# A change to a kernel

A Trainium2 kernel in Tile. Each change is traced through the code before it is run; then its result is given, and at the end why.

## The inputs

From the reference program:

~~~python
D_MODEL = 1024
BATCH = 1
SEQ = 512
DEPTH = 2
MIX_A = D_MODEL // 2
RET_HEADS = 4
RET_HEAD_DIM = (D_MODEL - MIX_A) // RET_HEADS
RET_WIDTH = RET_HEADS * RET_HEAD_DIM
IN_COLS = 2 * MIX_A + 4 * RET_WIDTH
CONV_WIDTH = 31
RET_CHUNK = 128
ROPE_BASE = 10000.0
S5_GROUP = 16
S5_GROUPS = D_MODEL // S5_GROUP
S5_STATE = 64
D_FF = 4 * D_MODEL
N_EVEN = (DEPTH + 1) // 2
N_ODD = DEPTH // 2
EPS = 1e-6
kernel_name = "hybrid_conv_retention_s5_adaln_encoder"
_drawn_inputs = setup_inputs
def setup_inputs(seed: int = 0) -> dict:
    key = jax.random.key(seed)
    ks = jax.random.split(key, 32)
    f32 = jnp.float32
    def nrm(k, shape, scale):
        return jax.random.normal(k, shape, f32) * scale
    P, G, Cg = S5_STATE, S5_GROUPS, S5_GROUP
    return {
        "x": nrm(ks[0], (BATCH, SEQ, D_MODEL), 1.0),
        "c": nrm(ks[1], (BATCH, D_MODEL), 1.0),
        "norm_g": 1.0 + nrm(ks[2], (DEPTH, 2, D_MODEL), 0.05),
        "ada_w": nrm(ks[3], (DEPTH, D_MODEL, 6 * D_MODEL), 0.5 * D_MODEL ** -0.5),
        "ada_b": nrm(ks[4], (DEPTH, 6 * D_MODEL), 0.02),
        "w_in": nrm(ks[5], (N_EVEN, D_MODEL, IN_COLS), D_MODEL ** -0.5),
        "conv_w": nrm(ks[6], (N_EVEN, CONV_WIDTH, MIX_A), CONV_WIDTH ** -0.5),
        "conv_b": nrm(ks[7], (N_EVEN, MIX_A), 0.02),
        "cln_g": 1.0 + nrm(ks[8], (N_EVEN, MIX_A), 0.05),
        "cln_b": nrm(ks[9], (N_EVEN, MIX_A), 0.02),
        "w_out": nrm(ks[10], (N_EVEN, MIX_A + RET_WIDTH, D_MODEL), (MIX_A + RET_WIDTH) ** -0.5),
        "s5_lam_re": -0.5 + nrm(ks[11], (N_ODD, 2, G, P), 0.01),
        "s5_lam_im": math.pi * jnp.arange(P, dtype=f32) + nrm(ks[12], (N_ODD, 2, G, P), 0.01),
        "s5_log_step": jax.random.uniform(ks[13], (N_ODD, 2, G), f32,
                                          math.log(1e-3), math.log(1e-1)),
        "s5_b_re": nrm(ks[14], (N_ODD, 2, G, P, Cg), (2 * Cg) ** -0.5),
        "s5_b_im": nrm(ks[15], (N_ODD, 2, G, P, Cg), (2 * Cg) ** -0.5),
        "s5_c_re": nrm(ks[16], (N_ODD, 2, G, Cg, P), 0.5),
        "s5_c_im": nrm(ks[17], (N_ODD, 2, G, Cg, P), 0.5),
        "s5_d": nrm(ks[18], (N_ODD, D_MODEL), 1.0),
        "w_glu_a": nrm(ks[19], (N_ODD, D_MODEL, D_MODEL), D_MODEL ** -0.5),
        "w_glu_b": nrm(ks[20], (N_ODD, D_MODEL, D_MODEL), D_MODEL ** -0.5),
        "w_fc1": nrm(ks[21], (DEPTH, D_MODEL, D_FF), D_MODEL ** -0.5),
        "w_fc2": nrm(ks[22], (DEPTH, D_FF, D_MODEL), D_FF ** -0.5),
        "norm_f": 1.0 + nrm(ks[23], (D_MODEL,), 0.05),
    }
def setup_inputs(seed=0):
    import zlib
    import numpy as np
    out = dict(_drawn_inputs(seed))
    spreads = {}
    factors = {'conv_b': 8.0,
     'cln_g': 7.474,
     'cln_b': 27.933,
     's5_lam_re': 200.0,
     's5_lam_im': 27.128,
     's5_log_step': 37.392,
     's5_b_re': 37.008,
     's5_b_im': 36.624,
     's5_c_re': 35.352,
     's5_c_im': 36.2}
    for name, (base, spread) in spreads.items():
        noise = np.random.default_rng([zlib.crc32(name.encode()), seed]).standard_normal(out[name].shape)
        drawn = base * np.exp(spread * noise) if base else spread * noise
        out[name] = jnp.asarray(drawn.astype(out[name].dtype))
    for name, factor in factors.items():
        out[name] = (out[name] * factor).astype(out[name].dtype)
    return out
~~~

## The kernel

This version passes the check below. Parts that the changes do not touch are left out, as marked.

~~~python
import math
import numpy as np
import concourse.bacc as bacc
import concourse.bass as bass
import concourse.tile as tile
from concourse import mybir
from contextlib import ExitStack
from concourse.bass_utils import run_bass_kernel_spmd as _run
F32 = mybir.dt.float32
F32R = mybir.dt.float32r
I32 = mybir.dt.int32
AF = mybir.ActivationFunctionType
ALU = mybir.AluOpType
MUL, ADD, SUB = ALU.mult, ALU.add, ALU.subtract
P = 128
S = 512
D = 1024
NT = D // P
FF = 4096
HEADS = 4
TAPS = 31
G = 64
L = 8
NK = S // L
EPS = 1e-6
def _units(w):
    k, m = w.shape
    v = w.reshape(k // 1024, 8, P, m // P, P)
    return np.ascontiguousarray(v.transpose(3, 0, 2, 1, 4)).reshape(m // P, k // 1024, P, 1024)
def _consts():
    half = 64
    inv = 10000.0 ** (-np.arange(0, P, 2, dtype=np.float64) / P)
    ang = np.arange(S, dtype=np.float64)[None, :] * inv[:, None]
    rope = np.empty((P, 2, S), np.float32)
    rope[:half, 0] = rope[half:, 0] = np.cos(ang)
    rope[:half, 1] = -np.sin(ang)
    rope[half:, 1] = np.sin(ang)
    gam = 1.0 - 2.0 ** (-5.0 - np.arange(HEADS, dtype=np.float64))
    dist = np.abs(np.arange(896)[None, :] - 384 - np.arange(P)[:, None]).astype(np.float64)
    dec = gam[None, :, None] ** dist[:, None, :] * P ** -0.5
    diag = np.zeros((16, G, 16), np.float32)
    diag[np.arange(16), :, np.arange(16)] = 1.0
# ... lines 43 to 51 left out
def _layout(i):
# ... lines 53 to 66 left out
    o["cvw"] = cw.reshape(P, 4 * TAPS)
    o["cvp"] = np.concatenate([f[n][0].reshape(4, P).T for n in ("conv_b", "cln_g", "cln_b")], axis=1)
    o["w_out"] = _units(f["w_out"][0])
    o["w_ga"] = _units(f["w_glu_a"][0])
    o["w_gb"] = _units(f["w_glu_b"][0])
# ... lines 72 to 74 left out
    for n in ("lam_re", "lam_im"):
        o[n] = f["s5_" + n][0].transpose(0, 2, 1).reshape(P, G)
    o["lstep"] = np.repeat(f["s5_log_step"][0][:, None, :], 64, axis=1).reshape(P, G)
    bc = [f["s5_" + n][0].transpose(0, 3, 1, 2) for n in ("c_re", "c_im")]
    bc += [f["s5_" + n][0].transpose(0, 2, 1, 3) for n in ("b_re", "b_im")]
    o["bc"] = np.stack(bc, axis=2).reshape(P, 4, 8, 128).transpose(2, 0, 1, 3)
    bt = np.stack([f["s5_" + n][0].transpose(3, 1, 0, 2).reshape(16, 16, 512) for n in ("b_re", "b_im")], axis=2)
    o["bt"] = np.repeat(bt.transpose(1, 0, 2, 3), 8, axis=1)
    o["dsk"] = np.broadcast_to(f["s5_d"][0].reshape(1, D), (16, D))
    o.update(_consts())
    return {k: np.ascontiguousarray(v) for k, v in o.items()}
def _fit(fn, lo, hi, deg):
    x = np.cos(np.pi * (np.arange(400) + 0.5) / 400) * (hi - lo) / 2 + (hi + lo) / 2
    return np.polynomial.Chebyshev.fit(x, fn(x), deg, domain=[lo, hi]).convert(
        kind=np.polynomial.Polynomial).coef
class Kern:
    def __init__(self, tc, a):
        self.tc, self.nc, self.a = tc, tc.nc, a
        self.bg = []
        self.debt = 0.0
        self.pin = False
        self.stack = ExitStack()
    def step(self, us):
        self.debt += us
        while self.debt > 0 and self.bg:
            try:
                c = next(self.bg[0])
                self.debt -= c
                self.spent = getattr(self, 'spent', 0) + c
            except StopIteration:
                self.bg.pop(0)
        if not self.bg:
            self.debt = 0.0
    def drain(self, until=None):
        while self.bg and (until is None or until in self.bg):
            self.step(1.0)
    def psum(self):
        return self.pp.tile([P, 512], F32, name="ps", tag="ps")
    def work(self, shape=(P, 512), dt=F32):
        return self.wk.tile(list(shape), dt, name="wk", tag="wk")
    def mm(self, out, lhsT, rhs, start=True, stop=True, **kw):
        i = self.nc.tensor.matmul(out, lhsT=lhsT, rhs=rhs, start=start, stop=stop, **kw)
        if self.pin:
            self.tc.keep_in_program_order(i)
        return i
    def load(self, out, src):
        self.tc.keep_in_program_order(self.nc.sync.dma_start(out, src))
    def load_unit(self, src):
        raw = self.raw.tile([P, 1024], F32, name="raw", tag="raw")
        self.load(raw, src)
        return raw
    def split_unit(self, raw):
        nc = self.nc
        hi = self.wh.tile([P, 1024], F32R, name="wh", tag="wh")
        lo = self.wl.tile([P, 1024], F32R, name="wl", tag="wl")
        nc.scalar.copy(hi, raw)
        nc.vector.tensor_tensor(lo, raw, hi.bitcast(F32), SUB)
        return hi, lo
    def unit(self, src):
        return self.split_unit(self.load_unit(src))
    def mm3(self, ps, w, k, x, first, last):
        hi, lo = w[0][:, k * P:(k + 1) * P], w[1][:, k * P:(k + 1) * P]
        self.mm(ps, hi, x[0], first, False)
        self.mm(ps, hi, x[1], False, False)
        self.mm(ps, lo, x[0], False, last)
    def gemm(self, srcs, xs, done, group=1, korder=range(8), pace=0.0):
        srcs = list(srcs)
        gs = group if isinstance(group, (list, tuple)) else [group]
        m = gi = 0
        while m < len(srcs):
            g = gs[min(gi, len(gs) - 1)]
            gi += 1
            part = srcs[m:m + g]
            ws = [self.unit(s) for s in part]
            pss = [self.psum() for _ in part]
            ks = list(korder)
            for n, k in enumerate(ks):
                for w, ps in zip(ws, pss):
                    self.mm3(ps, w, k, xs[k], n == 0, n == len(ks) - 1)
            for j, ps in enumerate(pss):
                done(m + j, ps)
                self.step(pace)
            m += len(part)
    def split(self, src, dst=None, tag=("hh", "hl")):
        nc = self.nc
        hi = self.hp.tile([P, 512], F32R, name=tag[0], tag=tag[0])
        lo = self.hp.tile([P, 512], F32R, name=tag[1], tag=tag[1])
        nc.scalar.copy(hi, src)
        nc.vector.tensor_tensor(lo, src, hi.bitcast(F32), SUB)
        return hi, lo
    def col_sums(self, ps, col, tiles):
        for b in range(4):
            for n, t in enumerate(tiles):
                self.mm(ps[:, col + b:col + b + 1], t[:, b * P:(b + 1) * P], self.one,
                        n == 0, n == len(tiles) - 1)
    def rsqrt(self, ps, n, scale):
        nc = self.nc
        v = self.sm.tile([P, 16], F32, name="rv", tag="rv")[:, :n]
        r = self.sm.tile([P, 16], F32, name="rr", tag="rr")[:, :n]
        t = self.sm.tile([P, 16], F32, name="rt", tag="rt")[:, :n]
        nc.vector.tensor_scalar(v, ps[:, :n], scale, EPS, MUL, ADD)
        nc.scalar.activation(t, v, AF.Sqrt)
        nc.vector.reciprocal(r, t)
        nc.vector.tensor_tensor(t, r, r, MUL)
        nc.vector.tensor_tensor(t, t, v, MUL)
        nc.vector.tensor_scalar(t, t, -0.5, 1.5, MUL, ADD)
        nc.vector.tensor_tensor(r, r, t, MUL)
        return r
    def bcast(self, ps, v):
        for b in range(4):
            self.mm(ps[:, b * P:(b + 1) * P], v[:, b:b + 1].broadcast_to([P, P]), self.ident)
    def add_sq(self, i, t):
        nc = self.nc
        if i == 0:
            self.ssq = self.acc.tile([P, 512], F32, name="ssq", tag="ssq")
            nc.scalar.activation(self.ssq, t, AF.Square)
        else:
            sq = self.work()
            nc.scalar.activation(sq, t, AF.Square)
            nc.vector.tensor_tensor(self.ssq, self.ssq, sq, ADD)
    def rstd(self):
        ps = self.psum()
        self.col_sums(ps, 0, [self.ssq])
        r = self.rsqrt(ps, 4, 1.0 / D)
        pb = self.psum()
        self.bcast(pb, r)
        return pb
    def norm_tile(self, i, pb, gs, sh, f32=False):
        nc = self.nc
        t = self.work()
        nc.vector.scalar_tensor_tensor(t, self.x[i], gs[:, i:i + 1], pb, MUL, MUL)
        if f32:
            h = self.work()
            nc.scalar.activation(h, t, AF.Identity, bias=sh[:, i:i + 1])
            return h
        hi = self.hp.tile([P, 512], F32R, name="hh", tag="hh")
        lo = self.hp.tile([P, 512], F32R, name="hl", tag="hl")
        nc.scalar.activation(hi, t, AF.Identity, bias=sh[:, i:i + 1])
        nc.vector.scalar_tensor_tensor(lo, t, sh[:, i:i + 1], hi.bitcast(F32), ADD, SUB)
        return hi, lo
    def ada_load(self, l, n):
        return [self.load_unit(self.a["adn"][l, n, h]) for h in range(2)]
    def ada_mm(self, blocks):
        ps = self.psum()
        for i, (l, n, raws) in enumerate(blocks):
            for h in range(2):
                for g in range(4):
                    self.mm(ps[32 * g:32 * g + 32, i * 256:(i + 1) * 256],
                            self.cT[:, 4 * h + g:4 * h + g + 1].broadcast_to([P, 32]),
                            raws[h][:, g * 256:(g + 1) * 256], h == 0, h == 1, tile_position=(0, 32 * g))
        w = 256 * len(blocks)
        row = self.sm.tile([P, 512], F32, name="adr", tag="adr")
        self.nc.scalar.copy(row[:, 0:w], ps[:, 0:w])
        for j in range(2 * len(blocks)):
            self.mm(ps[:, j:j + 1], row[:, j * P:(j + 1) * P], self.sel)
        return ps
    def ada_end(self, blocks, ps):
        nc = self.nc
        for i, (l, n, _) in enumerate(blocks):
            q = l * 48 + 2 * n
            nc.vector.tensor_tensor(self.mod[:, q:q + 2], ps[:, 2 * i:2 * i + 2], self.adab[:, q:q + 2], ADD)
            w, c = n // 4, 2 * (n % 4)
            if w in (1, 4):
                c += (2 * l + (w == 4)) * NT
                nc.vector.scalar_tensor_tensor(self.gs[:, c:c + 2], self.mod[:, q:q + 2], 1.0,
                                               self.ng[:, c:c + 2], ADD, MUL)
    def ada(self, blocks):
        self.ada_end(blocks, self.ada_mm(blocks))
    def ada_bg(self, l, ns):
        def get(n):
            return (l, n, self.ada_load(l, n))
        nxt = [get(n) for n in ns[:2]]
        for i in range(0, len(ns), 2):
            cur, nxt = nxt, []
            yield 0.0
            self.ada(cur)
            nxt = [get(n) for n in ns[i + 2:i + 4]]
            yield 0.3
    def modc(self, l, w):
        return self.mod[:, l * 48 + w * 8:l * 48 + w * 8 + 8]
    def gsc(self, l, w):
        return self.gs[:, (2 * l + w) * NT:(2 * l + w + 1) * NT]
    def mixer0(self):
        nc, tc, a = self.nc, self.tc, self.a
        with tc.tile_pool(name="mx", bufs=1) as mx:
            cvw = mx.tile([P, 4 * TAPS], F32, name="cvw")
            cvp = mx.tile([P, 12], F32, name="cvp")
            for i in range(8):
                self.add_sq(i, self.x[i])
            order = []
            for i in range(4):
                order += [a["w_av"][4 + i, 0], a["w_av"][i, 0]]
            def ld(n):
                return [(0, n, self.ada_load(0, n)), (0, n + 4, self.ada_load(0, n + 4))]
            cur = ld(0)
            pb = self.rstd()
            hs = []
            for n in range(4):
                self.ada(cur)
                for i in (2 * n, 2 * n + 1):
                    hs.append(self.norm_tile(i, pb, self.gsc(0, 0), self.modc(0, 0)))
                if n == 0:
                    ws = [self.unit(s) for s in order[:4]]
                    pss = [self.psum() for _ in ws]
                if n < 3:
                    cur = ld(n + 1)
                for k in (2 * n, 2 * n + 1):
                    for w, ps in zip(ws, pss):
                        self.mm3(ps, w, k, hs[k], k == 0, k == 7)
            self.load(cvw, a["cvw"])
            self.load(cvp, a["cvp"])
            mx2 = self.stack.enter_context(tc.tile_pool(name="mx2", bufs=1))
            rope = mx2.tile([P, 2, S], F32, name="rope")
            acc = [None] * 4
            sig = {}
            def conv(i, ap):
                ac = mx.tile([P, S], F32, name=f"cacc{i}", tag=f"cacc{i}")
                acc[i] = ac
                nc.scalar.activation(ac, ap[:, 0:S], AF.Identity, bias=cvp[:, i:i + 1],
                                     scale=cvw[:, i * TAPS:i * TAPS + 1])
                for t in range(1, TAPS):
                    nc.vector.scalar_tensor_tensor(ac, ap[:, t:t + S], cvw[:, i * TAPS + t:i * TAPS + t + 1],
                                                   ac, MUL, ADD)
                    yield 0.66
            def av_done(m, ps):
                i = m // 2
                if m % 2 == 0:
                    sg = self.work()
                    nc.scalar.activation(sg, ps, AF.Sigmoid)
                    sig[i] = sg
                    return
                ap = mx.tile([P, S + 30], F32, name="apad", tag="apad", bufs=2)
                nc.gpsimd.memset(ap[:, 0:15], 0.0)
                nc.gpsimd.memset(ap[:, S + 15:S + 30], 0.0)
                nc.vector.tensor_tensor(ap[:, 15:S + 15], ps, sig[i], MUL)
                self.bg.append(conv(i, ap))
            self.bg2 = self.ada_bg(0, list(range(8, 24)))
            def bg2():
                next(self.bg2, None)
            for m, ps in enumerate(pss):
                av_done(m, ps)
            self.gemm(order[4:], hs, lambda m, ps: (av_done(m + 4, ps), bg2()), pace=3.2)
            self.load(rope, a["k_rope"])
            qk = {}
            def rope_done(which):
                def f(m, ps):
                    t1 = self.work()
                    t2 = self.work()
                    sw = self.work()
                    nc.scalar.copy(sw[0:64], ps[64:128])
                    nc.scalar.copy(sw[64:128], ps[0:64])
                    nc.vector.tensor_tensor(t1, ps, rope[:, 0, :], MUL)
                    nc.vector.tensor_tensor(t2, sw, rope[:, 1, :], MUL)
                    r = mx2.tile([P, S], F32, name=f"{which}{m}", tag=f"{which}{m}")
                    nc.vector.tensor_tensor(r, t1, t2, ADD)
                    qk[which, m] = r
                    bg2()
                return f
            self.gemm([a["w_qk"][i, 0] for i in range(4)], hs, rope_done("q"), pace=2.6)
            self.gemm([a["w_qk"][4 + i, 0] for i in range(4)], hs, rope_done("k"), pace=2.6)
            vps = [self.psum() for _ in range(4)]
            for u in range(4):
                hi, lo = self.unit(a["w_v"][u])
                for kk in range(2):
                    k = 2 * u + kk
                    for t in range(4):
                        hh, hl = hs[k][0][:, t * P:(t + 1) * P], hs[k][1][:, t * P:(t + 1) * P]
                        wh, wl = hi[:, kk * 512:(kk + 1) * 512], lo[:, kk * 512:(kk + 1) * 512]
                        self.mm(vps[t], hh, wh, k == 0, False)
                        self.mm(vps[t], hh, wl, False, False)
                        self.mm(vps[t], hl, wh, False, k == 7)
                self.step(3.8)
                bg2()
            vt = []
            for t in range(4):
                v = mx2.tile([P, S], F32, name=f"v{t}", tag=f"v{t}")
                nc.scalar.copy(v, vps[t])
                vt.append(v)
            gt = {}
            def g_done(m, ps):
                sg = self.work()
                nc.scalar.activation(sg, ps, AF.Sigmoid)
                g = mx2.tile([P, S], F32, name=f"g{m}", tag=f"g{m}")
                nc.vector.tensor_tensor(g, ps, sg, MUL)
                gt[m] = g
            def load_dec(h):
                dec = mx2.tile([P, 896], F32, name="dec", tag="dec", bufs=3)
                self.load(dec, a["k_dec"][:, h, :])
                return dec
            decs = [load_dec(0), load_dec(1)]
            pm = {}
            rsq = []
            stat = self.psum()
            def scores(h):
                pm[h] = []
                dec = decs.pop(0)
                if h < 2:
                    decs.append(load_dec(h + 2))
                for j in range(4):
                    ps = self.psum()
                    self.mm(ps, qk["k", h][:, j * P:(j + 1) * P], qk["q", h])
                    t = mx2.tile([P, S], F32, name="pm", tag="pm", bufs=6)
                    nc.vector.tensor_tensor(t, ps, dec[:, (3 - j) * P:(3 - j) * P + S], MUL)
                    pm[h].append(t)
            def values(h):
                rp = self.psum()
                for j in range(4):
                    self.mm(rp, vt[j][:, h * P:(h + 1) * P], pm[h][j], j == 0, j == 3)
                sq = self.work()
                nc.scalar.activation(sq, rp, AF.Square)
                nc.vector.tensor_tensor(gt[h], rp, gt[h], MUL)
                self.col_sums(stat, 4 * h, [sq])
            def gate_unit(m):
                self.gemm([a["w_g"][m, 0]], hs, lambda _, ps: g_done(m, ps), pace=2.0)
            scores(0)
            for h in range(HEADS):
                gate_unit(h)
                if h < 3:
                    scores(h + 1)
                values(h)
                self.step(2.0)
                bg2()
            r = self.rsqrt(stat, 16, 1.0 / P)
            rs = []
            for h in range(HEADS):
                pb = self.psum()
                self.bcast(pb, r[:, 4 * h:4 * h + 4])
                nc.vector.tensor_tensor(gt[h], gt[h], pb, MUL)
                rs.append(self.split(gt[h]))
            self.drain()
            ps = self.psum()
            self.col_sums(ps, 0, acc)
            mean = self.sm.tile([P, 4], F32, name="mean", tag="mean")
            nc.vector.tensor_scalar(mean, ps[:, 0:4], 1.0 / 512, None, MUL)
            pm_ = self.psum()
            self.bcast(pm_, mean)
            sqs = []
            for i in range(4):
                nc.vector.tensor_tensor(acc[i], acc[i], pm_, SUB)
                sq = self.work()
                nc.scalar.activation(sq, acc[i], AF.Square)
                sqs.append(sq)
            ps = self.psum()
            self.col_sums(ps, 0, sqs)
            r = self.rsqrt(ps, 4, 1.0 / 512)
            pb = self.psum()
            self.bcast(pb, r)
            as_ = []
            for i in range(4):
                nc.vector.scalar_tensor_tensor(acc[i], acc[i], cvp[:, 4 + i:5 + i], pb, MUL, MUL)
                sg = self.work()
                nc.scalar.activation(sg, acc[i], AF.Sigmoid, bias=cvp[:, 8 + i:9 + i])
                nc.vector.scalar_tensor_tensor(acc[i], acc[i], cvp[:, 8 + i:9 + i], sg, ADD, MUL)
                as_.append(self.split(acc[i]))
            gate = self.modc(0, 2)
            def o_done(m, ps):
                xn = self.xp.tile([P, S], F32, name="x", tag="x")
                nc.vector.scalar_tensor_tensor(
                    xn.rearrange("p (j k) -> p k j", j=L), ps.rearrange("p (k j) -> p k j", j=L),
                    gate[:, m:m + 1], self.x[m].rearrange("p (k j) -> p k j", j=L), MUL, ADD)
                self.x[m] = xn
                self.add_sq(m, xn)
                bg2()
            self.gemm([a["w_out"][m, 0] for m in range(8)], as_ + rs, o_done, group=[4, 1],
                      korder=[4, 5, 6, 7, 0, 1, 2, 3])
            for _ in self.bg2:
                pass
            self.stack.pop_all().close()
    def mlp(self, l, pace=0.0, each=lambda n: None):
        nc, a = self.nc, self.a
        pb = self.rstd()
        hs = [self.norm_tile(i, pb, self.gsc(l, 1), self.modc(l, 3)) for i in range(8)]
        gate = self.modc(l, 5)
        for q in range(4):
            fs = []
            def f_done(m, ps):
                r = self.work()
                nc.scalar.activation(r, ps, AF.Relu)
                f = self.work()
                nc.scalar.activation(f, r, AF.Square)
                hi = self.fp.tile([P, 512], F32R, name="fh", tag="fh")
                lo = self.fp.tile([P, 512], F32R, name="fl", tag="fl")
                nc.scalar.copy(hi, f)
                nc.vector.tensor_tensor(lo, f, hi.bitcast(F32), SUB)
                fs.append((hi, lo))
                each(16 * q + m)
            self.gemm([a[f"fc1_{l}"][q * 8 + m, 0] for m in range(8)], hs, f_done,
                      group=[4, 1] if q == 0 else 1, pace=pace)
            def o_done(m, ps):
                nc.vector.scalar_tensor_tensor(self.x[m], ps, gate[:, m:m + 1], self.x[m], MUL, ADD)
                if q == 3:
                    self.add_sq(m, self.x[m])
                each(16 * q + 8 + m)
            self.gemm([a[f"fc2_{l}"][m, q] for m in range(8)], fs, o_done, pace=pace)
    def ops(self):
        V = self.nc.vector
        cost = [0.0]
        def charge(o):
            n = 1
            for d in o.shape[1:]:
                n *= d
            cost[0] += 0.07 + n / 960.0
        def take():
            c, cost[0] = cost[0], 0.0
            return c
        def tt(o, x, y, op=MUL):
            V.tensor_tensor(o, x, y, op)
            charge(o)
        def ts(o, x, s1, s2=None, op0=MUL, op1=None):
            V.tensor_scalar(o, x, s1, s2, op0, op1 if op1 is not None else (ADD if s2 is not None else ALU.bypass))
            charge(o)
        def stt(o, x, s, y, op0, op1):
            V.scalar_tensor_tensor(o, x, s, y, op0, op1)
            charge(o)
        def cp(o, x):
            V.tensor_copy(o, x)
            charge(o)
        def cmul(orr, oi, ar, ai, br, bi, t1, t2):
            tt(t1, ar, br)
            tt(t2, ai, bi)
            tt(orr, t1, t2, SUB)
            tt(t1, ar, bi)
            tt(t2, ai, br)
            tt(oi, t1, t2, ADD)
        return tt, ts, stt, cp, cmul, take
    def s5_powers(self, w1, w2, fr, fi, wo):
        nc, tc, a = self.nc, self.tc, self.a
        V = nc.vector
        tt, ts, stt, cp, cmul, take = self.ops()
        cnt = [0]
        def small():
            cnt[0] += 1
            return pa.tile([P, G], F32, name=f"s{cnt[0]}", tag=f"s{cnt[0]}")
        def wide():
            return pa.tile([P, 512], F32, name="wd", tag="wd", bufs=4)
        with tc.tile_pool(name="pa", bufs=1) as pa:
            t1, t2, t3, t4, t5 = (small() for _ in range(5))
            lr, li, dt, ph = small(), small(), small(), small()
            sgn = pa.tile([P, 1], F32, name="sgn")
            ki = pa.tile([P, G], I32, name="ki")
# ... lines 515 to 518 left out
            yield 0.0
            ts(lr, lr, -1e-4, None, ALU.min)
            MAGIC = 12582912.0
            ecoef = _fit(np.exp, -0.36, 0.36, 7)
            def exp(o, x):
                ts(t1, x, -150.0, 150.0, ALU.max, ALU.min)
                ts(t2, t1, float(np.float32(1 / math.log(2))), MAGIC, MUL, ADD)
                ts(t2, t2, MAGIC, None, SUB)
                c1 = 0.693359375
                stt(t1, t2, -c1, t1, MUL, ADD)
# ... lines 529 to 532 left out
                for d in range(5, 0, -1):
                    stt(t3, t3, float(ecoef[d]), t1, ADD, MUL)
                ts(t3, t3, float(ecoef[0]), None, ADD)
                yield take()
                ts(t2, t2, -252.0, 252.0, ALU.max, ALU.min)
                ts(t4, t2, 0.5, MAGIC, MUL, ADD)
                ts(t4, t4, MAGIC, None, SUB)
                tt(t2, t2, t4, SUB)
                yield take()
# ... lines 542 to 554 left out
            def parts(v, bits):
                res = []
                for _ in range(3):
                    e = math.floor(math.log2(abs(v)))
                    q = 2.0 ** (e - bits + 1)
                    p = math.floor(v / q) * q
                    res.append(p)
                    v -= p
                return res + [v]
# ... lines 564 to 585 left out
            pr = pa.tile([P, 9, G], F32, name="pr")
            pi = pa.tile([P, 9, G], F32, name="pi")
# ... lines 588 to 620 left out
            def unit(r, i):
                tt(t1, r, r)
                tt(t2, i, i)
                tt(t1, t1, t2, ADD)
                ts(t1, t1, -0.5, 1.5, MUL, ADD)
                tt(r, r, t1)
                tt(i, i, t1)
            def square(r, i):
                tt(t1, r, r)
                tt(t2, i, i)
                stt(i, i, 2.0, r, MUL, MUL)
                tt(r, t1, t2, SUB)
# ... lines 633 to 643 left out
            lo_r = pa.tile([P, G, 8], F32, name="lor")
            lo_i = pa.tile([P, G, 8], F32, name="loi")
            up_r = pa.tile([P, G, 8], F32, name="upr")
            up_i = pa.tile([P, G, 8], F32, name="upi")
# ... lines 648 to 688 left out
            B = 8
# ... lines 690 to 701 left out
    def s5_matrices(self, pl):
        nc, tc, a = self.nc, self.tc, self.a
        tt, ts, stt, cp, cmul, take = self.ops()
        w1 = pl.tile([P, 512], F32, name="w1")
        w2 = pl.tile([P, 512], F32, name="w2")
        fri = pl.tile([P, 2, G], F32, name="fri")
        wori = pl.tile([P, 2, G, 8], F32, name="wori")
# ... lines 709 to 711 left out
        B = 8
        with tc.tile_pool(name="pb", bufs=1) as pb_:
            def tl(n, shape, bufs=2):
                return pb_.tile([P] + shape, F32, name=n, tag=n, bufs=bufs)
            def load(h):
                gh = slice(h * 4, h * 4 + 4)
                pb = tl("pb", [2, 512])
                bt = tl("bt", [2, 512])
                for r in range(2):
                    nc.gpsimd.dma_start(pb[:, r, :], self.d_pw[r:r + 1, :, gh, :].rearrange(
                        "o j g q -> o j (g q)").broadcast_to([16, 8, 512]))
                nc.gpsimd.dma_start(bt, a["bt"][h])
                return pb, bt
            def load_bc(b):
                bc = tl("bc", [4, B, 16])
                nc.gpsimd.dma_start(bc.rearrange("p r g c -> p r (g c)"), a["bc"][b])
                return bc
# ... lines 729 to 793 left out
            zz = [pb_.tile([16, G, 16], F32, name=f"z{n}", tag=t, bufs=2)
# ... lines 795 to 813 left out
    def s5(self):
        nc, tc, a = self.nc, self.tc, self.a
        B = 8
        N = B * 66
        tiles = dict(bufs=1, reuse_waits="tile")
        def pin(i):
            return tc.keep_in_program_order(i)
        def tt(*args):
            pin(nc.vector.tensor_tensor(*args))
        with tc.tile_pool(name="s5", **tiles) as sp:
            def load(b):
                gsl = slice(b * B, (b + 1) * B)
                wi = sp.tile([P, B, 2, P], F32, name="wi", tag="wi", bufs=2)
                cs = sp.tile([P, 2, B, NK], F32, name="cs", tag="cs", bufs=2)
                t = sp.tile([P, B, P], F32, name="tt", tag="tt", bufs=2)
                e = sp.tile([P, B, 2, P], F32, name="e", tag="e", bufs=2)
                self.load(wi, self.d_wi[:, gsl])
                self.load(cs.rearrange("p r g k -> p r (g k)"), self.d_tab[b])
                self.load(t, self.d_t[:, gsl])
                self.load(e, self.d_e[:, gsl])
                return wi, e, t, cs
            sr = sp.tile([P, 2, B, 66], F32, name="sr")
            nc.gpsimd.memset(sr, 0.0)
            dcys = []
            for n in range(2):
                d = sp.tile([P, B, 66], F32, name=f"dcy{n}")
                nc.gpsimd.memset(d, 0.0)
                dcys.append(d)
            def decays(b):
                d = dcys[b % 2]
                m = self.m8[:, b * B:(b + 1) * B].rearrange("p (g o) -> p g o", o=1)
                nc.scalar.copy(d[0:64, :, 1:66], m[0:64].broadcast_to([64, B, 65]))
                nc.scalar.copy(d[64:128, :, 0:65], m[64:128].broadcast_to([64, B, 65]))
# ... lines 847 to 849 left out
            for i in range(8):
                h = self.norm_tile(i, pb, self.gsc(1, 0), self.modc(1, 0), f32=True)
                nc.scalar.dma_start(self.d_h[i], h)
                u = self.hp.tile([P, B, NK], F32, name="hl", tag="hl")
# ... lines 854 to 858 left out
            def inputs(b):
                wi = mats[b][0]
                sps = [self.psum(), self.psum()]
                for r in range(2):
                    for g in range(B):
                        self.mm(sps[r][:, g * NK:(g + 1) * NK], wi[:, g, r, :], us[b][:, g, :])
                return sps
            def scan(b, sps):
# ... lines 867 to 874 left out
                for r in range(2):
                    xt = sp.tile([P, 2 + N], F32, name="xt", tag=f"xt{r}", bufs=1)
# ... lines 877 to 882 left out
                for r in range(2):
                    w1, w2 = self.work(), self.work()
                    tt(p3(w1), xs[r], cc, MUL)
                    tt(p3(w2), xs[1 - r], ss, MUL)
                    o = sp.tile([P, B, NK], F32, name="hx", tag=f"hx{r}", bufs=2)
                    tt(o, p3(w1), p3(w2), SUB if r == 0 else ADD)
                    hx.append(o)
                return hx
            zraw, zs = {}, []
            def outputs(b, hx):
                _, e, t, _ = mats.pop(b)
                yp = self.psum()
                for g in range(B):
                    o = yp[:, g * NK:(g + 1) * NK]
                    self.mm(o, t[:, g, :], us[b][:, g, :], True, False)
                    self.mm(o, e[:, g, 0, :], hx[0][:, g, :], False, False)
                    self.mm(o, e[:, g, 1, :], hx[1][:, g, :], False, True)
                zy = self.work()
                pin(nc.scalar.activation(zy, yp, AF.Gelu_apprx_tanh))
                dv = self.d_z[b].rearrange("(g c) (i k) -> i c g k", g=B, i=L)
                for i in range(8):
                    nc.scalar.dma_start(dv[i], p3(zy)[16 * i:16 * i + 16])
                z = self.hp.tile([P, 512], F32R, name="hl", tag="hl")
                nc.gpsimd.dma_start(z.bitcast(F32), self.d_z[b])
                zraw[b] = z
            def halves(b):
                lo = zraw.pop(b)
                hi = self.hp.tile([P, 512], F32R, name="hh", tag="hh")
                pin(nc.scalar.copy(hi, lo.bitcast(F32)))
                tt(lo, lo.bitcast(F32), hi.bitcast(F32), SUB)
                zs.append((hi, lo))
            gate = self.modc(1, 2)
            keep = {}
            def done(n, ps):
                m = n // 2
                if n % 2 == 0:
                    sg = self.work()
                    nc.scalar.activation(sg, ps, AF.Sigmoid)
                    keep[m] = sg
                    return
                t = self.work()
                nc.vector.tensor_tensor(t, ps, keep.pop(m), MUL)
                nc.vector.scalar_tensor_tensor(self.x[m], t, gate[:, m:m + 1], self.x[m], MUL, ADD)
                self.add_sq(m, self.x[m])
            srcs = []
            for m in range(8):
                srcs += [a["w_gb"][m, 0], a["w_ga"][m, 0]]
            U, LAG = 4, 2
            raws = [self.load_unit(s) for s in srcs[:U]]
            ws, pss = [], []
            def glu(b, ws, pss):
                for w, ps in zip(ws, pss):
                    self.mm3(ps, w, b, zs[b], b == 0, b == 7)
            sps = inputs(0)
            self.pin = True
            for b in range(8):
# ... lines 939 to 945 left out
                if b >= LAG:
                    if not pss:
                        pss = [self.psum() for _ in ws]
                    halves(b - LAG)
                    glu(b - LAG, ws, pss)
                outputs(b, hx)
                if b + 2 < 8:
                    mats[b + 2] = load(b + 2)
        self.pin = False
        self.bg.append(self.ada_bg(1, list(range(12, 24))))
        with tc.tile_pool(name="wx", **tiles) as wx:
            w2, p2 = [], []
            for n in range(3):
                raw = self.load_unit(srcs[U + n])
                hi = wx.tile([P, 1024], F32R, name=f"wxh{n}")
                lo = wx.tile([P, 1024], F32R, name=f"wxl{n}")
                nc.scalar.copy(hi, raw)
                nc.vector.tensor_tensor(lo, raw, hi.bitcast(F32), SUB)
                w2.append((hi, lo))
            p2 = [self.psum() for _ in w2]
            for b in range(8 - LAG, 7):
                halves(b)
# ... lines 968 to 970 left out
            halves(7)
            glu(7, ws, pss)
            glu(7, w2, p2)
            for n, ps in enumerate(pss + p2):
                done(n, ps)
            k = U + len(w2)
            self.gemm(srcs[k:], zs, lambda n, ps: done(n + k, ps), pace=0.25)
            self.drain()
    def run(self, out):
        nc, tc, a = self.nc, self.tc, self.a
        PS, DR = bass.MemoryType.PSUM, bass.MemoryType.DRAM
        with tc.tile_pool(name="cst", bufs=1) as cst, \
                tc.tile_pool(name="xp", bufs=10) as self.xp, \
                tc.tile_pool(name="hp", bufs=8) as self.hp, \
                tc.tile_pool(name="raw", bufs=7) as self.raw, \
                tc.tile_pool(name="wh", bufs=4) as self.wh, \
                tc.tile_pool(name="wl", bufs=4) as self.wl, \
                tc.tile_pool(name="wk", bufs=8) as self.wk, \
                tc.tile_pool(name="acc", bufs=1) as self.acc, \
                tc.tile_pool(name="sm", bufs=2) as self.sm, \
                tc.tile_pool(name="dr", bufs=1, space=DR) as dr, \
                tc.tile_pool(name="pp", bufs=8, space=PS) as self.pp:
            def ct(name, shape):
                return cst.tile(shape, F32, name=name)
            self.one = ct("one", [P, 1])
            self.sel = ct("sel", [P, 1])
            nc.gpsimd.memset(self.one, 1.0)
            nc.gpsimd.memset(self.sel, 0.0)
            for g in range(4):
                nc.gpsimd.memset(self.sel[32 * g:32 * g + 1], 1.0)
            self.cT = ct("cT", [P, NT])
            cs = ct("cs", [P, NT])
            nc.sync.dma_start(self.cT, a["cT"])
            nc.scalar.activation(cs, self.cT, AF.Sigmoid)
            nc.vector.tensor_tensor(self.cT, self.cT, cs, MUL)
            self.x = []
            for i in range(8):
                x = self.xp.tile([P, S], F32, name="x", tag="x")
                nc.sync.dma_start(x, a["x"][i])
                self.x.append(x)
            self.ident = ct("ident", [P, P])
            self.ng = ct("ng", [P, 32])
            self.nf = ct("nf", [P, NT])
            self.adab = ct("adab", [P, 96])
            self.mod = ct("mod", [P, 96])
            self.gs = ct("gs", [P, 32])
            self.m8 = ct("m8", [P, G])
            nc.sync.dma_start(self.ident, a["k_id"])
            nc.sync.dma_start(self.ng, a["ng"])
            nc.sync.dma_start(self.adab, a["adab"])
            nc.sync.dma_start(self.nf, a["nf"])
            self.d_tab = dr.tile([8, P, 2, 512], F32, name="d_tab")
            self.d_pw = dr.tile([2, 8, G, P], F32, name="d_pw")
            self.d_e = dr.tile([P, G, 2, P], F32, name="d_e")
            self.d_wi = dr.tile([P, G, 2, P], F32, name="d_wi")
            self.d_kr = dr.tile([16, P, P], F32, name="d_kr")
            self.d_kk = dr.tile([16, G, 240], F32, name="d_kk")
            self.d_t = dr.tile([P, G, P], F32, name="d_t")
            self.d_h = dr.tile([8, P, 512], F32, name="d_h")
            self.d_z = dr.tile([8, P, 512], F32, name="d_z")
            self.mixer0()
            with tc.tile_pool(name="fp", bufs=8, side="right") as self.fp, tc.tile_pool(name="pl", bufs=1) as pl:
                self.bg.append(self.s5_matrices(pl))
                ada = self.ada_bg(1, list(range(12)))
                self.mlp(0, 3.4, lambda n: n % 4 == 3 and next(ada, None))
                for _ in ada:
                    pass
                print("left", len(self.bg), self.debt)
                s0 = self.spent
                self.drain()
                print("spent", s0, self.spent)
            self.s5()
            with tc.tile_pool(name="fp", bufs=8, side="right") as self.fp:
                self.mlp(1)
            pb = self.rstd()
            for i in range(8):
                o = self.work()
                nc.vector.scalar_tensor_tensor(o, self.x[i], self.nf[:, i:i + 1], pb, MUL, MUL)
                (nc.sync if i % 2 else nc.scalar).dma_start(out[i], o)
def build(body, arrays, out_shape, out_name="out"):
    nc = bacc.Bacc("TRN2", target_bir_lowering=False, num_devices=1)
    args = {n: nc.dram_tensor(n, v.shape, mybir.dt.from_np(v.dtype), kind="ExternalInput").ap()
            for n, v in arrays.items()}
    out = nc.dram_tensor(out_name, out_shape, F32, kind="ExternalOutput").ap()
    with tile.TileContext(nc, schedule_with_timeline_sim=True) as tc:
        body(tc, args, out)
    r = _run(nc, [arrays], core_ids=[0])
    return r.results[0][out_name]
def kernel(**inputs):
    arrays = _layout(inputs)
    o = build(lambda tc, a, out: Kern(tc, a).run(out), arrays, (NT, P, S))
    o = o.reshape(D, L, NK).transpose(2, 1, 0).reshape(1, S, D)
    return np.ascontiguousarray(o)
~~~

## The check

Each version is built for the chip and then run in the instruction-level simulator with its race detector on. The run must end, and the outputs must be finite and agree with the reference within bounds. A version can fail by a data race, a semaphore race, a deadlock, NaN or inf, wrong values, a read of memory that it has not written, or a refusal by the build. The simulator fills memory that was never written with NaN and refuses most reads of bytes that still belong to an earlier tile. Tile gives a tile its slot at its first write; tiles of one tag take their slots in the order in which the code first writes them, while other ready work may be reordered; a deadlock over slots is found when the kernel is built.

## Change 1, to the kernel above

~~~diff
--- before.py
+++ after.py
@@ -92,6 +92,7 @@
         self.tc, self.nc, self.a = tc, tc.nc, a
         self.bg = []
         self.debt = 0.0
+        self.fill = []
         self.pin = False
         self.stack = ExitStack()
     def step(self, us):
@@ -193,11 +194,19 @@
             nc.scalar.activation(sq, t, AF.Square)
             nc.vector.tensor_tensor(self.ssq, self.ssq, sq, ADD)
     def rstd(self):
+        fill, self.fill = self.fill, []
+        done = []
+        if fill:
+            done.append(self.ada_mm(fill[0]))
         ps = self.psum()
         self.col_sums(ps, 0, [self.ssq])
         r = self.rsqrt(ps, 4, 1.0 / D)
+        if fill:
+            done.append(self.ada_mm(fill[1]))
         pb = self.psum()
         self.bcast(pb, r)
+        for d in done:
+            self.ada_end(*d)
         return pb
     def norm_tile(self, i, pb, gs, sh, f32=False):
         nc = self.nc
@@ -225,11 +234,11 @@
         w = 256 * len(blocks)
         row = self.sm.tile([P, 512], F32, name="adr", tag="adr")
         self.nc.scalar.copy(row[:, 0:w], ps[:, 0:w])
+        return blocks, ps, row
+    def ada_end(self, blocks, ps, row):
+        nc = self.nc
         for j in range(2 * len(blocks)):
             self.mm(ps[:, j:j + 1], row[:, j * P:(j + 1) * P], self.sel)
-        return ps
-    def ada_end(self, blocks, ps):
-        nc = self.nc
         for i, (l, n, _) in enumerate(blocks):
             q = l * 48 + 2 * n
             nc.vector.tensor_tensor(self.mod[:, q:q + 2], ps[:, 2 * i:2 * i + 2], self.adab[:, q:q + 2], ADD)
@@ -239,7 +248,7 @@
                 nc.vector.scalar_tensor_tensor(self.gs[:, c:c + 2], self.mod[:, q:q + 2], 1.0,
                                                self.ng[:, c:c + 2], ADD, MUL)
     def ada(self, blocks):
-        self.ada_end(blocks, self.ada_mm(blocks))
+        self.ada_end(*self.ada_mm(blocks))
     def ada_bg(self, l, ns):
         def get(n):
             return (l, n, self.ada_load(l, n))
@@ -250,6 +259,8 @@
             self.ada(cur)
             nxt = [get(n) for n in ns[i + 2:i + 4]]
             yield 0.3
+    def ada_fill(self, l, ns):
+        self.fill = [[(l, n + i, self.ada_load(l, n + i)) for i in range(2)] for n in ns]
     def modc(self, l, w):
         return self.mod[:, l * 48 + w * 8:l * 48 + w * 8 + 8]
     def gsc(self, l, w):
@@ -281,6 +292,7 @@
                 for k in (2 * n, 2 * n + 1):
                     for w, ps in zip(ws, pss):
                         self.mm3(ps, w, k, hs[k], k == 0, k == 7)
+            del cur
             self.load(cvw, a["cvw"])
             self.load(cvp, a["cvp"])
             mx2 = self.stack.enter_context(tc.tile_pool(name="mx2", bufs=1))
@@ -308,7 +320,7 @@
                 nc.gpsimd.memset(ap[:, S + 15:S + 30], 0.0)
                 nc.vector.tensor_tensor(ap[:, 15:S + 15], ps, sig[i], MUL)
                 self.bg.append(conv(i, ap))
-            self.bg2 = self.ada_bg(0, list(range(8, 24)))
+            self.bg2 = self.ada_bg(0, list(range(8, 20)))
             def bg2():
                 next(self.bg2, None)
             for m, ps in enumerate(pss):
@@ -386,12 +398,38 @@
                 self.col_sums(stat, 4 * h, [sq])
             def gate_unit(m):
                 self.gemm([a["w_g"][m, 0]], hs, lambda _, ps: g_done(m, ps), pace=2.0)
+            as_ = []
+            def ln_mean():
+                pm_ = self.psum()
+                for i in range(4):
+                    self.mm(pm_, self.mean.broadcast_to([P, P]), acc[i], i == 0, i == 3)
+                sqs = []
+                for i in range(4):
+                    nc.vector.tensor_tensor(acc[i], acc[i], pm_, SUB)
+                    self.add_sq(i, acc[i])
+            def ln_norm():
+                ps = self.psum()
+                self.col_sums(ps, 0, [self.ssq])
+                r = self.rsqrt(ps, 4, 1.0 / 512)
+                pb = self.psum()
+                self.bcast(pb, r)
+                for i in range(4):
+                    nc.vector.scalar_tensor_tensor(acc[i], acc[i], cvp[:, 4 + i:5 + i], pb, MUL, MUL)
+                    sg = self.work()
+                    nc.scalar.activation(sg, acc[i], AF.Sigmoid, bias=cvp[:, 8 + i:9 + i])
+                    nc.vector.scalar_tensor_tensor(acc[i], acc[i], cvp[:, 8 + i:9 + i], sg, ADD, MUL)
+                    as_.append(self.split(acc[i]))
             scores(0)
             for h in range(HEADS):
                 gate_unit(h)
+                if h == 1:
+                    self.drain()
+                    ln_mean()
                 if h < 3:
                     scores(h + 1)
                 values(h)
+                if h == 2:
+                    ln_norm()
                 self.step(2.0)
                 bg2()
             r = self.rsqrt(stat, 16, 1.0 / P)
@@ -401,31 +439,6 @@
                 self.bcast(pb, r[:, 4 * h:4 * h + 4])
                 nc.vector.tensor_tensor(gt[h], gt[h], pb, MUL)
                 rs.append(self.split(gt[h]))
-            self.drain()
-            ps = self.psum()
-            self.col_sums(ps, 0, acc)
-            mean = self.sm.tile([P, 4], F32, name="mean", tag="mean")
-            nc.vector.tensor_scalar(mean, ps[:, 0:4], 1.0 / 512, None, MUL)
-            pm_ = self.psum()
-            self.bcast(pm_, mean)
-            sqs = []
-            for i in range(4):
-                nc.vector.tensor_tensor(acc[i], acc[i], pm_, SUB)
-                sq = self.work()
-                nc.scalar.activation(sq, acc[i], AF.Square)
-                sqs.append(sq)
-            ps = self.psum()
-            self.col_sums(ps, 0, sqs)
-            r = self.rsqrt(ps, 4, 1.0 / 512)
-            pb = self.psum()
-            self.bcast(pb, r)
-            as_ = []
-            for i in range(4):
-                nc.vector.scalar_tensor_tensor(acc[i], acc[i], cvp[:, 4 + i:5 + i], pb, MUL, MUL)
-                sg = self.work()
-                nc.scalar.activation(sg, acc[i], AF.Sigmoid, bias=cvp[:, 8 + i:9 + i])
-                nc.vector.scalar_tensor_tensor(acc[i], acc[i], cvp[:, 8 + i:9 + i], sg, ADD, MUL)
-                as_.append(self.split(acc[i]))
             gate = self.modc(0, 2)
             def o_done(m, ps):
                 xn = self.xp.tile([P, S], F32, name="x", tag="x")
@@ -435,10 +448,11 @@
                 self.x[m] = xn
                 self.add_sq(m, xn)
                 bg2()
-            self.gemm([a["w_out"][m, 0] for m in range(8)], as_ + rs, o_done, group=[4, 1],
-                      korder=[4, 5, 6, 7, 0, 1, 2, 3])
-            for _ in self.bg2:
-                pass
+                if m == 4:
+                    for _ in self.bg2:
+                        pass
+                    self.ada_fill(0, (20, 22))
+            self.gemm([a["w_out"][m, 0] for m in range(8)], as_ + rs, o_done, group=[4, 1])
             self.stack.pop_all().close()
     def mlp(self, l, pace=0.0, each=lambda n: None):
         nc, a = self.nc, self.a
@@ -465,6 +479,8 @@
                 if q == 3:
                     self.add_sq(m, self.x[m])
                 each(16 * q + 8 + m)
+                if q == 3 and m == 5 and l == 0:
+                    self.ada_fill(1, (8, 10))
             self.gemm([a[f"fc2_{l}"][m, q] for m in range(8)], fs, o_done, pace=pace)
     def ops(self):
         V = self.nc.vector
@@ -952,7 +968,7 @@
                 if b + 2 < 8:
                     mats[b + 2] = load(b + 2)
         self.pin = False
-        self.bg.append(self.ada_bg(1, list(range(12, 24))))
+        self.bg.append(self.ada_bg(1, list(range(12, 20))))
         with tc.tile_pool(name="wx", **tiles) as wx:
             w2, p2 = [], []
             for n in range(3):
@@ -974,8 +990,10 @@
             for n, ps in enumerate(pss + p2):
                 done(n, ps)
             k = U + len(w2)
-            self.gemm(srcs[k:], zs, lambda n, ps: done(n + k, ps), pace=0.25)
+            self.gemm(srcs[k:14], zs, lambda n, ps: done(n + k, ps), pace=0.25)
             self.drain()
+            self.ada_fill(1, (20, 22))
+            self.gemm(srcs[14:], zs, lambda n, ps: done(n + 14, ps))
     def run(self, out):
         nc, tc, a = self.nc, self.tc, self.a
         PS, DR = bass.MemoryType.PSUM, bass.MemoryType.DRAM
@@ -994,6 +1012,8 @@
                 return cst.tile(shape, F32, name=name)
             self.one = ct("one", [P, 1])
             self.sel = ct("sel", [P, 1])
+            self.mean = ct("mean", [P, 1])
+            nc.gpsimd.memset(self.mean, 1.0 / 512)
             nc.gpsimd.memset(self.one, 1.0)
             nc.gpsimd.memset(self.sel, 0.0)
             for g in range(4):
@@ -1031,8 +1051,8 @@
             self.mixer0()
             with tc.tile_pool(name="fp", bufs=8, side="right") as self.fp, tc.tile_pool(name="pl", bufs=1) as pl:
                 self.bg.append(self.s5_matrices(pl))
-                ada = self.ada_bg(1, list(range(12)))
-                self.mlp(0, 3.4, lambda n: n % 4 == 3 and next(ada, None))
+                ada = self.ada_bg(1, list(range(8)))
+                self.mlp(0, 3.4, lambda n: n % 8 == 6 and next(ada, None))
                 for _ in ada:
                     pass
                 print("left", len(self.bg), self.debt)
~~~

### Trace

1. Hunks in order.
- `__init__`: adds `self.fill`.
- `rstd`: runs `ada_mm` on two filled block pairs and `ada_end` after `bcast`. Touches tags "ps", "adr", "raw".
- `ada_mm`/`ada_end`/`ada`: the `sel` matmuls move into `ada_end`, and `row` is passed along.
- `ada_fill`: loads 2 x 2 blocks through `ada_load`, tag "raw".
- `del cur`: Python only.
- `bg2`: blocks 8..19 instead of 8..23.
- `ln_mean`, `ln_norm`: the conv layer norm moves inside the head loop. Touches "ps", "ssq", "wk", "rv/rr/rt", "hh", "hl".
- The old layer norm block and its `drain` are removed.
- `o_done`: at m == 4 it exhausts `bg2` and calls `ada_fill(0, (20, 22))`. `korder` becomes 0..7.
- `mlp`: `ada_fill(1, (8, 10))` at q == 3, m == 5, l == 0.
- `s5`: `ada_bg` covers 12..19, the gemm is split at 14, and `ada_fill(1, (20, 22))` sits between the halves.
- `run`: new constant `mean`, `ada_bg(1, range(8))`, new `each` condition.

2. Tag "raw", pool `bufs=7`. How many raw tiles does `ada_fill` make? `ada_load` returns `for h in range(2)`, 2 tiles a block. `ada_fill` has 2 values of n and `range(2)`: blocks 20, 21, 22, 23, so 8 tiles, called F1..F8. Their readers are only the matmuls in `ada_mm`, called from the next `rstd`.

3. Trips of the `w_out` gemm with `group=[4, 1]`. Units 0..3 form one group, and done(0..3) follows. Unit 4 is loaded, multiplied, and done(4) runs. The `bg2` tiles have been consumed by `self.ada(cur)` before this in code order, so all 7 slots can come free. Then F1..F8 are written in code order, followed by the raw tiles of units 5, 6, 7 (`self.unit(s)` calls `load_unit`, same tag). F1..F7 take the 7 slots, and F8 needs an eighth.

4. Does a slot come free for F8? `ada_mm(fill[0])` reads F1..F4 (blocks 20, 21) together with `self.cT`. It stands later in the code, at the top of `rstd` in `mlp(0)`, but it has no data dependence on units 5..7. `self.pin` is False here, so `mm` does not call `keep_in_program_order`, and ready work may be reordered. On data alone the matmuls could run early and release F1..F4. The data dependences do not close a cycle, so the output tile has to be tested.

5. The output of `ada_mm` is `ps = self.psum()`, tag "ps". Tiles of one tag are first written in the order the code writes them. In code order the "ps" tiles after done(4) are: unit 5, unit 6, unit 7, then the tile A of `ada_mm(fill[0])`. The first write of A must follow the first write of unit 5's tile, which is `self.mm(ps, hi, x[0], first, False)` in `mm3`. That matmul reads `hi` of unit 5. `hi` comes from `nc.scalar.copy(hi, raw)`, and that raw tile is first written after F8 by the same tag rule, with `load` also pinning the sync DMAs in program order.

6. The chain: the unit 5 load follows F8. F8 needs a slot. A slot needs all readers of one of F1..F7 to finish. Each of those readers writes A or the tile of `ada_mm(fill[1])`, and the earliest is the first write of A. A follows unit 5's first matmul, which needs the unit 5 load. The cycle is closed, whatever the timing. Free PSUM banks do not help, since the constraint is order and not count. This is a deadlock over slots, which the build finds.

7. Tags "hh" and "hl", `hp` `bufs=8`, met earlier in the code. `hs` holds 8 pairs, and `gate_unit(3)` reads all of them. `ln_norm` at h == 2 writes 4 more pairs through `split` before `gate_unit(3)` in code order. These need slots that free only when `gate_unit(3)` has run. Can it run ahead? Its "ps" tile follows `ps` and `pb` of `ln_norm` in first write, and those depend on `ssq` and `r`, not on the splits. Its raw, "wh" and "wl" tiles are independent of the splits.

8. The "wk" order there: `sg` tiles 0..3 of `ln_norm` come before `g_done`'s `sg`. Each is written from `acc[i]` and `pb` and released by the following `scalar_tensor_tensor`, none depending on a split. The splits only read `acc[i]`, which has its own tag. `pb` is released after the four scalings. PSUM live: `stat`, `pb`, the gate tile, within 8. None of these instructions is pinned, so the splits can be deferred until the gate matmuls end. Then 4 `as_` and 4 `rs` pairs fill 8 slots. This site resolves by reordering, unlike step 6.

9. `ln_mean`. `self.mean.broadcast_to([P, P])` as lhsT is an SBUF fp32 operand with step 0 on the free axis, the form `bcast` uses; output 512 fp32 columns, one bank. It sums `acc[i]/512` over 128 partitions and 4 tiles, with start at i == 0, giving the channel mean per token on every partition. `mean` is memset in `run` before `mixer0`. `self.drain()` precedes it, so all conv taps are traced first. `add_sq(0, ...)` opens a new "ssq" tile with `bufs=1`; the earlier one was last read by the first `rstd`. `ln_norm` reads it before `o_done(0)` opens the next. The values match the old block.

10. The drain at h == 1 touches `self.bg` only, which holds the conv generators. `korder` 0..7 with `as_ + rs` pairs weight slice k with input k as before, and only the sum order changes.

11. `rstd` with fills. Two "adr" rows live, `sm` `bufs=2`, fits. `ada_end` writes `ps[:, j:j + 1]` with start and stop True after the copy to `row`; each column is a single matmul, so cleared bits cost nothing. Blocks 20..23 are `modc(l, 5)`, written in `ada_end` inside `rstd` before `o_done` of `mlp` reads the gate. Blocks 8..11 of layer 1 are `modc(1, 2)`; they rely on an `rstd` call in `s5` that lies in left-out lines.

12. The other fill sites have the same shape. In `mlp(0)`, 8 raw tiles precede units 6 and 7 of the last fc2 gemm. In `s5`, 8 precede `srcs[14:]`. The `s5` site repeats the cycle of step 6 against the `rstd` of `mlp(1)`. Both come later than the `mixer0` site.

13. Weighing. The slot cycle at `ada_fill(0, (20, 22))` is certain: 8 tiles in 7 slots, with their release ordered behind a PSUM tile that needs a later raw tile. The "hh"/"hl" pressure of step 7 resolves by reordering, and would be the same kind of failure if it did not. The values check out. The forecast is a deadlock found at build time.

Verdict before the run: it deadlocks (chance of passing: 4 in 100).

### Result

The version deadlocked.

~~~text
DeadlockException: Deadlock detected!
Tile raw_2007 (needed by I-2008, InstDMACopy from kernel.py::122) is waiting for a slot of tag 'raw' (without tag= or offset=, a tile's tag is its name) of pool 'raw' (bufs=7); all of that tag's slots are held by raw_1993, raw_1995, raw_1997, raw_1999, raw_2001, raw_2003, raw_2005.
If the tiles on a line above must be live at the same time, raise bufs= for their tag or give some of them another tag.
  line 1081, in kernel: o = build(lambda tc, a, out: Kern(tc, a).run(out), arrays, (NT, P, S))
  line 1075, in build: with tile.TileContext(nc, schedule_with_timeline_sim=True) as tc:
~~~

## Trying a fix

Step 6: `raw_2007` is F8, and the seven holders `raw_1993` to `raw_2005` are F1 to F7. A repair must leave slots for later units, so the second pair loads in `rstd`. At fc2 `m == 5`, `ada_bg` holds four more raw tiles until `m == 6`; that fill must follow.

~~~diff
--- before.py
+++ after.py
@@ -199,9 +199,10 @@
         if fill:
             done.append(self.ada_mm(fill[0]))
+            late = fill[1]()
         ps = self.psum()
         self.col_sums(ps, 0, [self.ssq])
         r = self.rsqrt(ps, 4, 1.0 / D)
         if fill:
-            done.append(self.ada_mm(fill[1]))
+            done.append(self.ada_mm(late))
         pb = self.psum()
         self.bcast(pb, r)
@@ -261,5 +262,7 @@
             yield 0.3
     def ada_fill(self, l, ns):
-        self.fill = [[(l, n + i, self.ada_load(l, n + i)) for i in range(2)] for n in ns]
+        def get(n):
+            return [(l, n + i, self.ada_load(l, n + i)) for i in range(2)]
+        self.fill = [get(ns[0]), lambda: get(ns[1])]
     def modc(self, l, w):
         return self.mod[:, l * 48 + w * 8:l * 48 + w * 8 + 8]
@@ -480,5 +483,5 @@
                     self.add_sq(m, self.x[m])
                 each(16 * q + 8 + m)
-                if q == 3 and m == 5 and l == 0:
+                if q == 3 and m == 6 and l == 0:
                     self.ada_fill(1, (8, 10))
             self.gemm([a[f"fc2_{l}"][m, q] for m in range(8)], fs, o_done, pace=pace)
~~~

Each fill now holds four raw tiles across the remaining units, leaving three slots. The second pair follows the first pair's matmuls, so no later unit stands in its way. At `m == 6` the last `ada_bg` pair is already consumed in code order. No pool grows. The remaining risk is the left-out lines of `s5`, which likely call `rstd`, and the "hh"/"hl" order in `ln_norm`; the message lists only "raw", which speaks for both tags having resolved. Chance of passing: 83 in 100.

The patched version passed the check.

The run confirms that the build finds an order for all tiles of "raw" and that the outputs agree; the patched version was not run on a chip. The patch cures the fault for the check. It gives up prefetching each second pair under the remaining units, and the fc2 fill now covers unit 7 alone. No run tested the `m == 6` hunk by itself. Calling `ada_fill` after each gemm's last unit is another place, untried.

## Why change 1 failed

Tile first writes the tiles of one tag in code order, so a prefetched tile whose reader's output shares tag "ps" with later units cannot be released before those units have their own raw tiles. The count comes from the code, the order from Tile's rule.

Before the change, `ada_bg` called `self.ada(cur)` before it loaded the next pair, so at most four raw tiles waited across other units.

On a chip. The build stops while the instructions are being ordered, so no program exists and nothing reaches a chip.

The trace in hindsight. Steps 2, 3, 5 and 6 decided it. The message names no call site; the likely one is `ada_fill(0, (20, 22))`, the first in code order.

Step 12 counted the fill tiles at the `mlp(0)` site but not the four that `ada_bg` still held there.

The patched version keeps `ln_norm` at h == 2, so the "hh"/"hl" doubt of steps 7 and 8 closes as traced, in the build and simulator only. Step 11 rested on an `rstd` call in left-out lines of `s5`, and said so; the `mlp(0)` site of step 12 rests on the same call. The two later sites were not run in isolation.

To carry over. When a change prefetches tiles whose readers come later in the code, count them, together with tiles of that tag already held, against `bufs`, and check that a slot is left, or comes free in turn, for each tile of that tag written in between. A reader cannot run early if its output tile shares a tag with a tile that stands earlier in the code and whose first write needs those later loads.
